# A change to a kernel

A Trainium2 kernel in raw Bass. Each change is traced through the code before it is run; then its result is given, and at the end why.

## The inputs

From the reference program:

~~~python
D_MODEL = 2048
BATCH = 1
SEQ = 256
DEPTH = 2
HEAD_DIM = 128
ATTN_WIDTH = D_MODEL // 2
N_HEADS_A = ATTN_WIDTH // HEAD_DIM
IDX_HEADS = 16
IDX_DIM = 64
INDEX_TOPK = 256
Q_BLOCK = 128
REL_BUCKETS = 32
REL_MAX_DIST = 128
CONV_CH = D_MODEL // 2
CONV_WIDTH = 31
POOL_WINDOWS = (2, 4, 8, 16)
POOL_GROUPS = len(POOL_WINDOWS)
POOL_CH = D_MODEL // POOL_GROUPS
N_GROUPS = 4
EXPERTS_PER_GROUP = 4
N_EXPERTS = N_GROUPS * EXPERTS_PER_GROUP
EXPERT_FF = D_MODEL // 4
INNER_TOPK = 2
IN_SPLITS = (ATTN_WIDTH, HEAD_DIM, HEAD_DIM, IDX_HEADS * IDX_DIM, IDX_DIM, IDX_HEADS, 2 * CONV_CH)
IN_WIDTH = sum(IN_SPLITS)
MIX_WIDTH = ATTN_WIDTH + CONV_CH
N_EVEN = (DEPTH + 1) // 2
N_ODD = DEPTH // 2
NORM_EPS = 1e-6
kernel_name = "dsa_conformer_pool_hmoe_hybrid"
_drawn_inputs = setup_inputs
def setup_inputs(seed: int = 0) -> dict:
    key = jax.random.key(seed)
    ks = jax.random.split(key, 24)
    def nrm(k, shape, scale):
        return jax.random.normal(k, shape, jnp.float32) * scale
    def gain(k, shape):
        return 1.0 + 0.05 * jax.random.normal(k, shape, jnp.float32)
    return {
        "x": nrm(ks[0], (BATCH, SEQ, D_MODEL), 1.0),
        "rel_bias": nrm(ks[1], (REL_BUCKETS, N_HEADS_A), 0.5),
        "mix_norm_e": gain(ks[2], (N_EVEN, D_MODEL)),
        "w_in_e": nrm(ks[3], (N_EVEN, D_MODEL, IN_WIDTH), D_MODEL ** -0.5),
        "q_norm_e": gain(ks[4], (N_EVEN, HEAD_DIM)),
        "k_norm_e": gain(ks[5], (N_EVEN, HEAD_DIM)),
        "conv_w_e": nrm(ks[6], (N_EVEN, CONV_WIDTH, CONV_CH), CONV_WIDTH ** -0.5),
        "conv_b_e": nrm(ks[7], (N_EVEN, CONV_CH), 0.02),
        "conv_ln_g_e": gain(ks[8], (N_EVEN, CONV_CH)),
        "conv_ln_b_e": nrm(ks[9], (N_EVEN, CONV_CH), 0.02),
        "w_out_e": nrm(ks[10], (N_EVEN, MIX_WIDTH, D_MODEL), MIX_WIDTH ** -0.5),
        "mix_norm_o": gain(ks[11], (N_ODD, D_MODEL)),
        "pool_w_o": nrm(ks[12], (N_ODD, POOL_GROUPS, POOL_CH, POOL_CH), POOL_CH ** -0.5),
        "pool_scale_o": gain(ks[13], (N_ODD, D_MODEL)),
        "ffn_norm": gain(ks[14], (DEPTH, D_MODEL)),
        "router_group_w": nrm(ks[15], (DEPTH, D_MODEL, N_GROUPS), D_MODEL ** -0.5),
        "router_group_b": nrm(ks[16], (DEPTH, N_GROUPS), 0.01),
        "router_expert_w": nrm(ks[17], (DEPTH, D_MODEL, N_EXPERTS), D_MODEL ** -0.5),
        "router_expert_b": nrm(ks[18], (DEPTH, N_EXPERTS), 0.01),
        "w_gate": nrm(ks[19], (DEPTH, N_EXPERTS, D_MODEL, EXPERT_FF), D_MODEL ** -0.5),
        "w_up": nrm(ks[20], (DEPTH, N_EXPERTS, D_MODEL, EXPERT_FF), D_MODEL ** -0.5),
        "w_down": nrm(ks[21], (DEPTH, N_EXPERTS, EXPERT_FF, D_MODEL), EXPERT_FF ** -0.5),
    }
def setup_inputs(seed=0):
    import zlib
    import numpy as np
    out = dict(_drawn_inputs(seed))
    spreads = {}
    factors = {'q_norm_e': 2.822,
     'k_norm_e': 2.755,
     'conv_ln_b_e': 3.107,
     'router_group_b': 3.613,
     'router_expert_b': 4.706}
    for name, (base, spread) in spreads.items():
        noise = np.random.default_rng([zlib.crc32(name.encode()), seed]).standard_normal(out[name].shape)
        drawn = base * np.exp(spread * noise) if base else spread * noise
        out[name] = __import__('jax').numpy.asarray(drawn.astype(out[name].dtype))
    for name, factor in factors.items():
        out[name] = (out[name] * factor).astype(out[name].dtype)
    return out
~~~

## The kernel

This version passes the check below. Parts that the changes do not touch are left out, as marked.

~~~python
from contextlib import ExitStack
import numpy as np
import concourse.bass as bass
from concourse import mybir
ALU = mybir.AluOpType
ACT = mybir.ActivationFunctionType
F32 = mybir.dt.float32
I32 = mybir.dt.int32
F32R = mybir.dt.float32r
X = mybir.AxisListType.X
P = 128
D = 2048
SEQ = 256
NT = SEQ // P
KC = D // P
HEADS, HD = 8, 128
# ... lines 17 to 20 left out
CC = CCH // P
PAD = TAPS - 1
WINDOWS = (2, 4, 8, 16)
NG, EPG = 4, 4
# ... lines 25 to 32 left out
IQ0 = 1280
IK0 = 2304
GA0 = 2384
# ... lines 36 to 42 stand in the diff
ROUND = NG * EPG * 12
PASS_BLOCKS = EPG * 12
# ... lines 45 to 50 left out
V_CB, V_LG, V_LB, V_QN, V_KN = 0, CC, 2 * CC, 3 * CC, 3 * CC + 1
# ... lines 52 to 65 left out
JOBS = mixer0_jobs()
JOB_AT = {name: i for i, (name, _) in enumerate(JOBS)}
BANKS = dict(JOBS)
# ... lines 69 to 73 left out
def owner_before(name, bank):
    before = [n for n, banks in JOBS[:JOB_AT[name]] if bank in banks]
# ... lines 76 to 81 left out
def build(nc, a):
    x_in, out = a["x"], a["out"]
    ctx = ExitStack()
    with ctx:
        def sb(name, shape, dt=F32):
            return ctx.enter_context(nc.sbuf_tensor(name, shape, dt))
        def sem(name):
            return ctx.enter_context(nc.semaphore(name))
        x_sb = sb("x_sb", [P, NT, D])
        xn = sb("xn", [P, NT * D])
        split_hi = sb("split_hi", [P, SPLITS, HALF], F32R)
        split_lo = sb("split_lo", [P, SPLITS, HALF], F32R)
        cat = sb("cat", [P, 4 * D], F32R)
        ring = sb("ring", [P, RING, BLK])
# ... lines 96 to 108 stand in the diff
        before = const_sb[:, P:2 * P]
        slot_no = const_sb[:, 2 * P:3 * P]
# ... lines 111 to 117 stand in the diff
            assert at + n <= WORK, (at, n)
            flat = work[:, at:at + n]
            if len(shape) == 2:
                flat = flat.rearrange("p (a b) -> p a b", b=shape[1])
# ... lines 122 to 127 stand in the diff
        conv, o = cut(o, CC, SEQ)
        iqT, o = cut(o, CC, SEQ)
        ikT, o = cut(o, SEQ)
        kT, o = cut(o, SEQ)
        v_sb, o = cut(o, NT, P)
        k_sb, o = cut(o, NT, P)
# ... lines 134 to 140 stand in the diff
        ksq, o = cut(o, 8)
        hsq, o = cut(o, NT, HEADS)
        hms, o = cut(o, NT, HEADS)
        hrs, o = cut(o, NT, HEADS)
# ... lines 145 to 152 stand in the diff
        mean_sb = il_relu[:, 0, 0:SEQ]
        rvar = top8[:, 0, 0:NT]
# ... lines 155 to 163 stand in the diff
            return [cat[:, at + i * a * b:at + (i + 1) * a * b].rearrange("p (a b) -> p a b", b=b) for i in range(2)]
        hT = cat_cut(0, KC, SEQ)
        convT = cat_cut(0, CC, SEQ)
        attnT = cat_cut(2 * D, HEADS, SEQ)
        dT = cat_cut(0, KC, SEQ)
# ... lines 169 to 181 stand in the diff
        pick, o3 = cut(o3, NT, P)
        comb_now, o3 = cut(o3, NT, EPG)
        comb_slot, o3 = cut(o3, EPG)
        lgt, o3 = cut(o3, NT, 20)
# ... lines 186 to 200 left out
        assert o3 <= GAIN_AT
        vec_rows = conv.rearrange("p a b -> p (a b)")[:, 0:3 * P].rearrange("p (a b) -> p a b", a=3)
        one_hot = conv.rearrange("p a b -> p (a b)")[0:BUCKETS, 512:1024]
        rel_sb = conv.rearrange("p a b -> p (a b)")[0:BUCKETS, 1024:1024 + HEADS]
        bias_row = conv.rearrange("p a b -> p (a b)")[0:HEADS, 1536:2048]
        npass_i = sb("npass_i", [P, 4], I32)
        ps = ctx.enter_context(nc.psum_tensor("ps", [P, 8, 512], F32))
        bias_dram = nc.dram_tensor("bias_dram", [HEADS, 512], F32, kind="Internal").ap()
        DVE_CHUNKS = ((0, 1), (4, 5))
        POOL_CHUNKS, SHARED_CHUNKS = (3, 2), (6, 7)
# ... lines 211 to 220 stand in the diff
        x_stored = sem("x_stored")
        down_started = sem("down_started")
# ... lines 223 to 229 left out
        xn_done = sem("xn_done")
        xT_done = sem("xT_done")
        xT_out = sem("xT_out")
# ... lines 233 to 266 left out
        mixer_in = [sem(f"mixer_in{s}") for s in range(RING)]
# ... lines 268 to 276 left out
        gain_in = sem("gain_in")
# ... lines 278 to 284 left out
        for l in range(2):
            moe.append({n: sem(f"{n}_{l}") for n in (
# ... lines 287 to 290 left out
            moe[l]["in"] = [sem(f"moe_in{l}_{s}") for s in range(RING)]
# ... lines 292 to 296 left out
        def kvi_block(kq):
            def parts(slot):
                out = []
                for h in range(2):
                    rows = slice(4 * kq + 2 * h, 4 * kq + 2 * h + 2)
                    mid, end = h * HALF + 2 * KVW, h * HALF + 2 * (KVW + IKW)
# ... lines 303 to 327 left out
        def unit_done(eng, l, p, e, kind):
            eng.wait_ge(moe[l]["used"], p * (2 * PASS_BLOCKS) + (8 * (UNITS.index((e, kind)) + 1) + SPLITS))
        def moe_slot(l, j):
            return (MOE0[l] + j) % RING
        def wait_for_job(eng, name):
            if name in STREAM_END:
                eng.wait_ge(mixer_used, STREAM_END[name])
            else:
                eng.wait_ge(job_done, job_number(name))
# ... lines 337 to 339 left out
        def emptied(name):
# ... lines 341 to 343 left out
            return {"a": (u_done, i + 1), "g": (th_done, i + 1), "flip": (bias_out, 1), "kvi": (k_scaled, 2), "iq": (iq_out, i + 1),
                    "kT": (kT_out, 1), "il": (relu_done, i + 1), "q": (qn_done, 2 * i + 2), "qT": (qT_out, i + 1),
# ... lines 346 to 351 stand in the diff
            for t in range(NT):
                sp.dma_start(x_sb[:, t, :], x_in[0, t * P:(t + 1) * P, :]).then_inc(x_loaded[t], 16)
            sp.dma_start(gain, a["mix_norm_e"].partition_broadcast(P)).then_inc(gain_in, 16)
            def small_loads():
                for dst, name in ((rel_sb, "rel_bias"), (one_hot, "one_hot")):
                    sp.dma_start(dst, a[name]).then_inc(rows_in, 16)
                row = lambda name, n: a[name][0].rearrange("(c p) -> c p", p=P)
                for at, src, n in ((V_CB, row("conv_b_e", CC), CC), (V_LG, row("conv_ln_g_e", CC), CC),
                                   (V_LB, row("conv_ln_b_e", CC), CC), (V_QN, a["q_norm_e"], 1),
                                   (V_KN, a["k_norm_e"], 1)):
                    sp.dma_start(vec_rows[at:at + n, 0, :], src).then_inc(rows_in, 16)
# ... lines 363 to 377 stand in the diff
                    small_loads()
                if b >= RING:
                    sp.wait_ge(mixer_lo, 2 * (b - RING + 1))
                for dst, src in parts(s):
                    sp.dma_start(dst, src).then_inc(mixer_in[s], 16)
            def load_moe(l, g, j):
                sp.dma_start(ring[:, moe_slot(l, j):moe_slot(l, j) + 1, :], moe_source(l, g, j)) \
                    .then_inc(moe[l]["in"][moe_slot(l, j)], 16)
            def stream_round(l, base):
                split = moe[l]["lo"]
                with sp.Fori(0, NG - 1) as g:
                    for j in range(RING, PASS_BLOCKS):
                        sp.wait_ge(split, g * (2 * PASS_BLOCKS) + 2 * (base + j - RING + 1))
                        if UNITS[j // 4] == (0, "d") and j % 4 == 0:
                            sp.sem_inc(down_started, 1)
                        load_moe(l, g, j)
                    for j in range(RING):
                        sp.wait_ge(split, g * (2 * PASS_BLOCKS) + 2 * (base + PASS_BLOCKS + j - RING + 1))
                        load_moe(l, g + 1, j)
                for j in range(RING, PASS_BLOCKS):
                    sp.wait_ge(split, 2 * ((NG - 1) * PASS_BLOCKS + base + j - RING + 1))
                    load_moe(l, NG - 1, j)
            for l in range(2):
                for j in range(RING):
                    owner = MOE0[l] + j - RING
                    if l == 0:
                        sp.wait_ge(mixer_lo, 2 * (owner + 1))
                    elif owner < POOL0:
                        sp.wait_ge(moe[0]["lo"], splits_more + 2 * (owner - MOE0[0] + 1))
                    else:
                        sp.wait_ge(pool_lo, 2 * (owner - POOL0 + 1))
                    load_moe(l, 0, j)
                stream_round(l, 0)
                sp.wait_ge(moe[l]["route_done"], 1)
                more = sp.value_load(npass_i[0:1, 2 * l + 1:2 * l + 2], min_val=0, max_val=NG)
                with sp.If(more > 0):
                    for j in range(RING):
                        sp.wait_ge(moe[l]["lo"], 2 * (ROUND + j - RING + 1))
                        load_moe(l, 0, j)
                    stream_round(l, ROUND)
                if l == 0:
                    splits_more = more * (2 * PASS_BLOCKS)
                    for g in range(NG):
                        sp.wait_ge(moe[0]["lo"], splits_more + 2 * (ROUND - RING + g + 1))
# ... lines 422 to 424 left out
                else:
                    for i in range(8):
                        t, b = i // 4, i % 4
                        sp.wait_ge(moe[1]["x_moved"], more * 8 + (8 * (NG - 1) + i + 2))
                        cols = slice(b * 512, (b + 1) * 512)
                        sp.dma_start(out[0, t * P:(t + 1) * P, cols], x_sb[:, t, cols]).then_inc(x_stored, 16)
            sp.wait_ge(x_stored, 16 * 8)
        @block.gpsimd
        def _(pool):
            def root(i):
                pool.wait_ge(sq_done, NT * (i + 1))
                nc.gpsimd.tensor_scalar(meansq[:, i], sumsq[:, i], 1.0 / D, EPS, ALU.mult, ALU.add) \
                    .then_inc(ms_done, 1)
                pool.wait_ge(ms_done, i + 1)
                nc.gpsimd.tensor_tensor(rstd[:, i], meansq[:, i], minus_half[:, 0:NT], ALU.pow) \
                    .then_inc(rstd_done, 1)
            def head_root(n, dst, tmp, src, width):
                nc.gpsimd.tensor_scalar(tmp, src, 1.0 / HD, EPS, ALU.mult, ALU.add).then_inc(head_ms, 1)
                pool.wait_ge(head_ms, n + 1)
                nc.gpsimd.tensor_tensor(dst, tmp, minus_half[:, 0:width], ALU.pow).then_inc(head_rs, 1)
# ... lines 445 to 447 left out
            def step(ins):
                ins.then_inc(pool_step, 1)
# ... lines 450 to 456 stand in the diff
                for w in range(first, last):
                    if w + 1 < last:
                        if w > first:
                            pool.wait_ge(pool_step, steps[0])
# ... lines 461 to 467 stand in the diff
            pool.wait_ge(vec_out, 1)
            for i in range(2):
                convolve(POOL_CHUNKS[0], 16 * i, (16, TAPS)[i])
                for t in range(NT):
                    pool.wait_ge(hsq_done, NT * i + t + 1)
                    heads = slice(4 * i, 4 * i + 4)
                    head_root(1 + NT * i + t, hrs[:, t, heads], hms[:, t, heads], hsq[:, t, heads], 4)
            convolve(POOL_CHUNKS[1], 0, TAPS)
            for n in range(SHARED_TAPS):
# ... lines 477 to 480 left out
                before = conv[:, c, :] if w else vec_sb[:, V_CB + c:V_CB + c + 1].to_broadcast([P, SEQ])
                step(nc.gpsimd.tensor_tensor(conv[:, c, :], products[n % 4], before, ALU.add))
            pool.wait_ge(ln_step, 4)
            nc.gpsimd.tensor_tensor(rstd_conv, rvar, minus_half[:, 0:NT], ALU.pow).then_inc(ln_pool, 1)
            def add_passes(l):
# ... lines 486 to 488 left out
                with pool.Fori(1, n) as p:
                    for i in range(8):
                        t, b = i // 4, i % 4
                        pool.wait_ge(m["staged"], (p - 1) * 8 + (i + 1))
                        cols = x_sb[:, t, b * 512:(b + 1) * 512]
                        nc.gpsimd.tensor_tensor(cols, stage[:, i % STAGES, :], cols, ALU.add).then_inc(m["x_moved"], 1)
# ... lines 495 to 500 left out
        def _(act):
# ... lines 502 to 511 left out
            def load_gain(i, row):
                act.wait_ge(xn_done, NT * i)
                act.dma_start(gain, row.partition_broadcast(P)).then_inc(gain_in, 16)
# ... lines 515 to 518 left out
            def split_to(end):
                for u in range(at[0], end):
                    b, n = u // 2, 2 * (KVW + IKW) if u // 2 in kvi_at else HALF
                    if u % 2 == 0:
                        act.wait_ge(mixer_in[b % RING], mixer_landed(b))
                    if u >= SPLITS:
                        act.wait_ge(mixer_used, u - SPLITS + 1)
                    copy(split_hi[:, u % SPLITS, 0:n], raw_half(b % RING, u % 2, n)).then_inc(mixer_hi, 1)
                at[0] = end
            def split_past(name, more):
                split_to(STREAM_END[name] + more)
# ... lines 530 to 541 left out
            copy(bias_row, ps[0:HEADS, 3, :]).then_inc(vec_out, 1)
# ... lines 543 to 555 left out
            act.dma_start(bias_up, bass.AP(tensor=bias_dram.tensor, offset=0,
                                           ap=[[1, P], [512, HEADS], [1, SEQ]])).then_inc(bias_loaded, 16)
# ... lines 558 to 570 left out
            copy(bias_sb.rearrange("p h s -> p (h s)"), ps[:, 2:6, :].rearrange("p b n -> p (b n)")).then_inc(bias_out, 1)
            split_past("iq1", 1)
            iq_copy(1)
            for i in range(12):
# ... lines 575 to 578 left out
                nc.scalar.activation(il_relu[:, i % 2, :], ps[:, BANKS[f"il{i}"][0], :], ACT.Relu).then_inc(relu_done, 1)
# ... lines 580 to 594 left out
            for i in range(4):
# ... lines 596 to 598 left out
                wait_job(f"qT{i}")
# ... lines 600 to 615 left out
            for i in range(6):
# ... lines 617 to 619 left out
                dst = pT0[:, i * 512:(i + 1) * 512] if i < 2 else pT1[:, (i - 2) // 2, (i % 2) * 512:(i % 2) * 512 + 512]
                copy(dst, ps[:, BANKS[f"pT{i}"][0], :]).then_inc(pT_out, 1)
# ... lines 622 to 631 left out
            for n in range(SHARED_TAPS):
                c, w = SHARED_CHUNKS[n % 2], n // 2
                if n >= len(products):
                    act.wait_ge(pool_step, POOL_STEPS + n - len(products) + 1)
                copy(products[n % 4], uT[:, c, w:w + SEQ], cw_sb[:, w * CC + c:w * CC + c + 1]).then_inc(tap_made, 1)
# ... lines 637 to 639 left out
            for h in range(2):
                act.wait_ge(ln_step, 2 + h)
                half = slice(4 * h, 4 * h + 4)
                nc.scalar.activation(vsq[:, half, :], conv[:, half, :], ACT.Square).then_inc(squared, 1)
            split_past("wa3", 4)
            def hi_of_conv(j):
                act.wait_ge(conv_done, j + 1)
                copy(convT[0][:, 2 * j:2 * j + 2, :], conv[:, 2 * j:2 * j + 2, :]).then_inc(conv_hi, 1)
            for j in range(4):
                act.wait_ge(ln_step, 5 + j)
                for c in (2 * j, 2 * j + 1):
                    last = nc.scalar.activation(conv[:, c, :], conv[:, c, :], ACT.Identity,
# ... lines 652 to 654 left out
                nc.scalar.activation(th_conv[:, 2 * j:2 * j + 2, :], conv[:, 2 * j:2 * j + 2, :], ACT.Tanh) \
# ... lines 656 to 659 left out
            load_gain(1, a["ffn_norm"][0:1, :])
            split_to(STREAM_END["wc3"])
            def moe_act(l):
                m = moe[l]
                norm(1 if l == 0 else 3)
                for q in range(0, 8, 2):
                    t, kq = q // 4, q % 4
                    act.wait_ge(xT_done, 8 * (1 + l) + q + 1)
                    copy(hT32[:, 4 * kq:4 * kq + 4, t * P:(t + 1) * P], ps[:, q, :].rearrange("p (k s) -> p k s", k=4)) \
                        .then_inc(xT_out, 1)
                def split(p, first, last):
                    for u in range(first, last):
                        if u % 2 == 0:
                            act.wait_ge(m["in"][moe_slot(l, u // 2)],
                                        p * (16 * PASS_BLOCKS // RING) + 16 * (u // 2 // RING + 1))
# ... lines 675 to 679 left out
                act.wait_ge(m["exp_in"], 2)
                nc.scalar.activation(ex_e, el, ACT.Exp).then_inc(m["exp_out"], 1)
# ... lines 682 to 689 stand in the diff
                        .then_inc(m["slots_hi"], 1)
                for q in range(4):
# ... lines 692 to 695 left out
                def one_pass(p, first_pass=False):
# ... lines 697 to 706 left out
                    for u in range(4, 19):
                        split(p, u, u + 1)
                        if not first_pass and u - 3 in SCATTER_AT:
# ... lines 710 to 713 left out
                            if i >= STAGES:
                                act.wait_ge(m["x_moved"], (p - 1) * 8 + (i - STAGES + 2))
                            copy(stage[:, i % STAGES, :], ps[:, BANK_Y + i % 4, :]).then_inc(m["staged"], 1)
# ... lines 717 to 740 left out
                    one_pass(p)
                unit_done(act, l, more + (NG - 1), EPG - 1, "d")
# ... lines 743 to 754 stand in the diff
                    act.wait_ge(mix_done, 2 * (u // 2 - 1))
                copy(split_hi[:, u % SPLITS, :], raw_half((POOL0 + u // 2) % RING, u % 2)).then_inc(pool_hi, 1)
            moe_act(1)
        @block.vector
        def _(dve):
            tt = nc.vector.tensor_tensor
            ts = nc.vector.tensor_scalar
            stt = nc.vector.scalar_tensor_tensor
            nc.vector.memset(minus_half[:], -0.5)
# ... lines 764 to 768 left out
            def norm(i, permuted):
                if i:
                    dve.wait_ge(x_ready, i)
                else:
# ... lines 773 to 785 stand in the diff
                    stt(out=dst, in0=src, scalar=rstd[:, i, t:t + 1], in1=by, op0=ALU.mult, op1=ALU.mult).then_inc(xn_done, 1)
            def low(dst, full, hi):
                return tt(dst, full, hi.bitcast(F32), ALU.subtract)
            def split_channels():
                for q in range(8):
                    t, kq = q // 4, q % 4
                    at = (slice(None), slice(4 * kq, 4 * kq + 4), slice(t * P, (t + 1) * P))
# ... lines 793 to 805 left out
            def convolve(first, last):
                for n in range(first, last):
# ... lines 808 to 812 left out
                    else:
                        dve.wait_ge(conv_step, n - 1)
                        stt(out=conv[:, c, :], in0=uT[:, c, w:w + SEQ], scalar=tap, in1=conv[:, c, :],
                            op0=ALU.mult, op1=ALU.add).then_inc(conv_step, 1)
# ... lines 817 to 828 left out
            def split_past(name, more, taps=0):
                split_to(STREAM_END[name] + more, taps)
            def gated_input(i):
# ... lines 832 to 834 left out
                stt(out=uT[:, 4 * i:4 * i + 4, PAD:PAD + SEQ], in0=th_glu, scalar=1.0,
                    in1=ps[:, first:first + 2, :].rearrange("p b (c s) -> p (b c) s", s=SEQ),
                    op0=ALU.add, op1=ALU.mult).then_inc(u_done, 1)
                dve.wait_ge(u_done, i + 1)
            def normalise_q(i):
                for t in range(NT):
                    dve.wait_ge(qsq_done, NT * i + t + 1)
                    nc.vector.tensor_reduce(hsq[:, t, 4 * i:4 * i + 4],
                                            qn[:, t, 512 * i:512 * i + 512].rearrange("p (h d) -> p h d", h=4),
                                            X, ALU.add).then_inc(hsq_done, 1)
# ... lines 845 to 853 left out
            for t in range(NT):
                ts(k_sb[:, t, :], ps[:, t, 0:P], ksq[:, 4 + t:5 + t], None, ALU.mult).then_inc(k_scaled, 1)
# ... lines 856 to 875 left out
            for r in range(TOPK // 8):
# ... lines 877 to 879 left out
                for t in range(NT):
                    S = (t + 1) * P
                    src = picked if r else score
                    if r:
                        dve.wait_ge(topk_step, n - 2)
                    nc.vector.max(top8[:, t, :], src[:, t, 0:S]).then_inc(topk_step, 1)
                    n += 1
                    dve.wait_ge(topk_step, n)
                    nc.vector.match_replace(picked[:, t, 0:S], top8[:, t, :], src[:, t, 0:S], TAKEN).then_inc(topk_step, 1)
# ... lines 889 to 895 left out
            for t in range(NT):
                S = (t + 1) * P
                stt(out=picked[:, t, 0:S], in0=picked[:, t, 0:S], scalar=NEG, in1=causal[:, SEQ - S:SEQ],
                    op0=ALU.add, op1=ALU.add).then_inc(topk_step, 1)
            split_past("q0", 1)
            dve.wait_ge(topk_step, n + 4)
            for t, (dst, src) in enumerate(((logits0, bias_sb[:, :, P:SEQ]), (bias_sb, bias_sb))):
                S = (t + 1) * P
                tt(dst, src, picked[:, t, 0:S].unsqueeze(1).to_broadcast([P, HEADS, S]), ALU.add).then_inc(logit_step, 1)
# ... lines 905 to 913 left out
            for t, (flat, lg) in enumerate(((flat0, logits0), (flat1, bias_sb))):
                wait_job(f"lg{t}")
                first, end = BANKS[f"lg{t}"][0], BANKS[f"lg{t}"][-1] + 1
                src = ps[:, first:end, :].rearrange("p b n -> p (b n)")
                stt(out=flat, in0=src, scalar=HD ** -0.5, in1=flat, op0=ALU.mult, op1=ALU.add).then_inc(logit_step, 1)
# ... lines 919 to 938 left out
            def add_x(n, t, bank):
                cols = x_sb[:, t, n * 512:(n + 1) * 512]
                tt(cols, ps[:, bank, :], cols, ALU.add).then_inc(x_added, 1)
# ... lines 942 to 945 left out
            for n in range(3):
                split_past(f"wa{n}", 2, 4)
                add_job(f"wa{n}")
            split_past("wa3", 0, 4)
            convolve(at[1], DVE_TAPS)
            wait_job("mean")
            ts(mean_sb, ps[:, BANKS["mean"][0], 0:SEQ], 1.0 / CCH, None, ALU.mult).then_inc(ln_step, 1)
            dve.wait_ge(ln_step, 1)
# ... lines 954 to 967 stand in the diff
                two = conv[:, 2 * j:2 * j + 2, :]
                tt(two, two, ps[:, BANKS["rstd"][0], 0:SEQ].unsqueeze(1).to_broadcast([P, 2, SEQ]), ALU.mult).then_inc(ln_step, 1)
            def silu(j):
                dve.wait_ge(th_conv_done, j + 1)
                two = conv[:, 2 * j:2 * j + 2, :]
                stt(out=two, in0=th_conv[:, 2 * j:2 * j + 2, :], scalar=1.0, in1=two, op0=ALU.add, op1=ALU.mult) \
                    .then_inc(conv_done, 1)
            def lo_of_conv(j):
                dve.wait_ge(conv_hi, j + 1)
                two = slice(2 * j, 2 * j + 2)
                low(convT[1][:, two, :], conv[:, two, :], convT[0][:, two, :]).then_inc(conv_lo, 1)
# ... lines 979 to 990 left out
            for n in range(4):
                split_past(f"wc{n}", min(2, 4 * (3 - n)))
                if n == 0:
                    dve.wait_ge(x_added, 8)
# ... lines 995 to 1001 stand in the diff
                turned_channels(1 + l)
                def split(p, first, last):
                    for u in range(first, last):
                        dve.wait_ge(m["hi"], p * (2 * PASS_BLOCKS) + (u + 1))
                        low(split_lo[:, u % SPLITS, :], raw_half(moe_slot(l, u // 2), u % 2), split_hi[:, u % SPLITS, :]) \
# ... lines 1007 to 1009 left out
                def chain(ins):
                    steps[0] += 1
                    ins.then_inc(m["route_step"], 1)
                    dve.wait_ge(m["route_step"], steps[0])
                def first_max(dst, src, val):
                    chain(nc.vector.tensor_reduce(val, src, X, ALU.max))
                    chain(tt(t4a, src, val.to_broadcast([P, NT, 4]), ALU.is_equal))
                    chain(tt(t4a, t4a, prio.unsqueeze(1).to_broadcast([P, NT, 4]), ALU.mult))
                    chain(nc.vector.tensor_reduce(gmax, t4a, X, ALU.max))
# ... lines 1019 to 1026 stand in the diff
                tick_off().then_inc(m["exp_in"], 1)
                dve.wait_ge(m["exp_out"], 1)
                chain(nc.vector.tensor_reduce(col(1), ex_g, X, ALU.add))
                chain(nc.vector.reciprocal(col(2), col(1)))
# ... lines 1031 to 1033 left out
                chain(tt(p4, lgt[:, :, NG:20].rearrange("p t (g e) -> p t g e", g=NG),
                         oneh.unsqueeze(3).to_broadcast([P, NT, NG, EPG]), ALU.mult))
                chain(nc.vector.tensor_reduce(el, prod.rearrange("p t (g e) -> p t e g", g=NG), X, ALU.add))
                first_max(sel1, el, col(3))
                chain(stt(out=t4b, in0=sel1, scalar=NEG, in1=el, op0=ALU.mult, op1=ALU.add))
# ... lines 1039 to 1077 left out
                def y_lo(p, b):
                    dve.wait_ge(m["y_hi"], p * 4 + (b + 1))
                    cols = slice(b * 512, (b + 1) * 512)
                    low(y[1][:, cols], ps[:, BANK_Y + b, :], y[0][:, cols]).then_inc(m["y_lo"], 1)
                def add_y(p, i):
                    t, b = i // 4, i % 4
                    dve.wait_ge(m["scattered"], p * 8 + (i + 1))
                    cols = x_sb[:, t, b * 512:(b + 1) * 512]
                    tt(cols, ps[:, BANK_Y + b, :], cols, ALU.add).then_inc(m["x_moved"], 1)
# ... lines 1087 to 1089 left out
                def one_pass(p, first_pass=False):
                    def gate(e):
                        dve.wait_ge(m["th_gate_done"], p * EPG + (e + 1))
                        stt(out=gated[:, e % 2, :], in0=th_gate[:, e % 2, :], scalar=1.0, in1=ps[:, e % 2, :],
                            op0=ALU.add, op1=ALU.mult).then_inc(m["gated_done"], 1)
# ... lines 1095 to 1145 left out
                    add_y(more + (NG - 1), i)
                dve.wait_ge(m["x_moved"], n * 8 + 1)
# ... lines 1148 to 1154 stand in the diff
                    .then_inc(pool_lo, 1)
            for u in range(SPLITS):
# ... lines 1157 to 1161 left out
            for i in range(8):
# ... lines 1163 to 1168 left out
                tt(mixed[:, i % 2, :], ps[:, i, :], scale_bc[:, g * 512:(g + 1) * 512], ALU.mult).then_inc(mix_step, 1)
                dve.wait_ge(mix_step, 2 * i + 1)
                cols = x_sb[:, t, g * 512:(g + 1) * 512]
                tt(cols, mixed[:, i % 2, :], cols, ALU.add).then_inc(mix_step, 1)
# ... lines 1173 to 1176 left out
        def _(pe):
            mm = nc.tensor.matmul
# ... lines 1179 to 1182 left out
            def turn_vectors():
# ... lines 1184 to 1188 left out
                mm(ps[0:HEADS, 3, :], rel_sb, one_hot, start=True, stop=True).then_inc(vec_done, 1)
            def turn_x(i, n):
                for q in range(8):
                    t, kq = q // 4, q % 4
                    if kq == 0:
                        pe.wait_ge(xn_done, NT * i + t + 1)
# ... lines 1195 to 1219 left out
            def channels_job(name, between=lambda q: None):
                start_job(name)
                for q in range(8):
                    between(q)
                    w = next_unit(2, 512)
                    for k in range(2):
                        first, end = q == 0 and k == 0, q == 7 and k == 1
# ... lines 1227 to 1241 left out
            def kvi_job():
                start_job("kvi")
                for q in range(8):
# ... lines 1245 to 1248 left out
                    for k in range(2):
                        first, end = q == 0 and k == 0, q == 7 and k == 1
# ... lines 1251 to 1387 left out
            out_job("wa3", attnT, beside_wa3)
            pe.wait_ge(conv_step, DVE_TAPS)
            pe.wait_ge(pool_step, POOL_STEPS + SHARED_TAPS)
            channel_sum("mean", conv, 1)
# ... lines 1392 to 1396 left out
            for t in range(NT):
                last = mm(ps[:, BANKS["rstd"][0], t * P:(t + 1) * P], ones[:], rstd_diag[:, t, :], start=True, stop=True)
            last.then_inc(job_done, 1)
# ... lines 1400 to 1413 stand in the diff
                mm(ps[:, BANK_T, 0:NG], before, oneh[:, 0, :], start=True, stop=True)
                mm(ps[:, BANK_T, 8:8 + NG], ones[:], oneh[:, 0, :], start=True, stop=False)
                mm(ps[:, BANK_T, 8:8 + NG], before, oneh[:, 1, :], start=False, stop=True)
                mm(ps[:, BANK_T, 16:16 + NG], ones[:], oneh[:, 0, :], start=True, stop=False)
                mm(ps[:, BANK_T, 16:16 + NG], ones[:], oneh[:, 1, :], start=False, stop=True).then_inc(m["rank_done"], 1)
                def gather(p, quads=range(4)):
                    pe.wait_ge(m["pick_ready"], p + 1)
                    for q in quads:
                        if q >= 2:
                            pe.wait_ge(m["gather_out"], p * 4 + (q - 1))
                        for k in range(4 * q, 4 * q + 4):
                            for t in range(NT):
                                last = mm(ps[:, GATHER_BANK[q], (k % 4) * P:(k % 4 + 1) * P],
# ... lines 1427 to 1502 left out
                    one_pass(p)
                for i in range(8):
# ... lines 1505 to 1511 stand in the diff
                   start=True, stop=False)
                last = mm(ps[:, bank, off + P:off + SEQ], xn[:, D + c * P:D + (c + 1) * P],
                          band[:, 1, g * SEQ + P:(g + 1) * SEQ], start=False, stop=True)
# ... lines 1515 to 1528 left out
def shape_constants():
    i = np.arange(P)
    before = (i[:, None] < i[None, :]).astype(np.float32)
# ... lines 1532 to 1543 left out
    band = np.zeros((SEQ, NG, SEQ), np.float32)
# ... lines 1545 to 1547 left out
    band = band.reshape(NT, P, NG * SEQ).transpose(1, 0, 2)
# ... lines 1549 to 1561 left out
~~~

## The check

Each version is built for the chip and then run in the instruction-level simulator with its race detector on. The run must end, and the outputs must be finite and agree with the reference within bounds. A version can fail by a data race, a semaphore race, a deadlock, NaN or inf, wrong values, a read of memory that it has not written, or a refusal by the build. The simulator fills memory that was never written with NaN and refuses most reads of bytes that still belong to an earlier tile.

## Change 1, to the kernel above

~~~diff
--- before.py
+++ after.py
@@ -36,7 +36,7 @@
 GG0 = 3408
 KVW = 256
 IKW = 80
-RING = 6
+RING = 8
 BLK = 4 * 512
 HALF = BLK // 2
 SPLITS = 4
@@ -96,13 +96,13 @@
         const_sb = sb("const_sb", [P, 4 * P + SEQ + 8])
         vec_sb = sb("vec_sb", [P, V_ROWS])
         cw_sb = sb("cw_sb", [P, CW_ROWS])
-        router_w = sb("router_w", [P, 2, KC, 20])
-        router_b = sb("router_b", [P, 2, 20])
+        router_w = sb("router_w", [P, KC, 20])
+        router_b = sb("router_b", [P, 20])
         ones = sb("ones", [P, P])
         sumsq = sb("sumsq", [P, 4, NT])
         meansq = sb("meansq", [P, 4, NT])
         rstd = sb("rstd", [P, 4, NT])
-        minus_half = sb("minus_half", [P, SEQ])
+        minus_half = sb("minus_half", [P, 8])
         tick = sb("tick", [P, 24])
         upside = const_sb[:, 3 * P + SEQ + 8:]
         ident = const_sb[:, 0:P]
@@ -111,7 +111,7 @@
         causal = const_sb[:, 3 * P:3 * P + SEQ]
         prio = const_sb[:, 3 * P + SEQ:3 * P + SEQ + 4]
         pickT = sb("pickT", [P, NT, P], F32R)
-        WORK = 13448
+        WORK = 9968
         work = sb("work", [P, WORK])
         def cut(at, *shape):
             n = int(np.prod(shape))
@@ -122,6 +122,7 @@
             if len(shape) == 3:
                 flat = flat.rearrange("p (a b c) -> p a b c", b=shape[1], c=shape[2])
             return flat, at + n
+        STAGES = 3
         GAIN_AT = CC * (PAD + SEQ) + CC * SEQ
         gain, _ = cut(GAIN_AT, D)
         uT, o = cut(0, CC, PAD + SEQ)
@@ -134,7 +135,8 @@
         ik2, o = cut(o, NT, P)
         iw_sb, o = cut(o, NT, IH)
         il_relu, o = cut(o, 2, 512)
-        tap_out, o = cut(o, 2, SEQ)
+        tap_out = k_sb.rearrange("p t d -> p (t d)").rearrange("p (i s) -> p i s", s=SEQ)
+        tap_out2 = ik2.rearrange("p t d -> p (t d)")
         score, o = cut(o, NT, SEQ)
         picked, o = cut(o, NT, SEQ)
         top8, o = cut(o, NT, 8)
@@ -145,8 +147,8 @@
         smax, o = cut(o, NT, HEADS)
         ssum, o = cut(o, NT, HEADS)
         srec, o = cut(o, NT, HEADS)
-        bias_sb, o = cut(o, HEADS, SEQ)
-        logits0, o = cut(o, HEADS, P)
+        bias_sb = xn[:, NT * HEADS * HD:].rearrange("p (h s) -> p h s", h=HEADS)
+        logits0 = il_relu.rearrange("p a b -> p (a b)").rearrange("p (h s) -> p h s", h=HEADS)
         bias_up = uT.rearrange("p a b -> p (a b)")[:, 0:HEADS * SEQ].rearrange("p (h s) -> p h s", h=HEADS)
         th_glu = logits0.rearrange("p h s -> p (h s)").rearrange("p (c s) -> p c s", s=SEQ)
         th_conv = uT.rearrange("p a b -> p (a b)")[:, 0:CC * SEQ].rearrange("p (h s) -> p h s", h=CC)
@@ -155,9 +157,9 @@
         rstd_conv = top8[:, 0, NT:2 * NT]
         rstd_diag = il_relu[:, 1, 0:SEQ].rearrange("p (t s) -> p t s", t=NT)
         vsq = iqT
-        products = [tap_out[:, 0, :], tap_out[:, 1, :], il_relu[:, 0, SEQ:], il_relu[:, 1, SEQ:]]
+        products = [tap_out[:, 0, :], tap_out2, il_relu[:, 0, SEQ:], il_relu[:, 1, SEQ:]]
         qn = xn[:, 0:NT * HEADS * HD].rearrange("p (t c) -> p t c", t=NT)
-        qT = xn[:, NT * HEADS * HD:].rearrange("p (h s) -> p h s", h=HEADS)
+        qT = iqT
         pT0 = qn.rearrange("p t c -> p (t c)")[:, 0:HEADS * P]
         pT1 = iqT.rearrange("p a b -> p (a b)").rearrange("p (s c) -> p s c", s=2)
         def cat_cut(at, a, b):
@@ -169,13 +171,12 @@
         hgT = cat_cut(0, KC, P)
         actT = cat_cut(2 * D, FC, P)
         y = [cat[:, (2 + i) * D:(3 + i) * D] for i in range(2)]
-        scale_bc, o2 = cut(8020, D)
-        band, o2 = cut(o2, NT, 4 * SEQ)
+        scale_bc = gain
+        next_gain, o2 = cut(0, D)
         mixed, o2 = cut(o2, 2, 512)
-        hT32, _ = cut(8020, KC, SEQ)
-        STAGES = 3
+        band, _ = cut(GAIN_AT + D + STAGES * 512, NT, 4 * SEQ)
+        hT32, _ = cut(0, KC, SEQ)
         stage, end = cut(GAIN_AT + D, STAGES, 512)
-        assert end <= 8020
         th_gate, o3 = cut(0, 2, 512)
         gated, o3 = cut(o3, 2, 512)
         act, o3 = cut(o3, 512)
@@ -211,10 +212,12 @@
         DVE_TAPS = 4 * TAPS
         POOL_STEPS = 2 * TAPS * len(POOL_CHUNKS)
         SHARED_TAPS = TAPS * len(SHARED_CHUNKS)
-        const_in = sem("const_in")
+        router_in = sem("router_in")
         rows_in = sem("rows_in")
         x_loaded = [sem(f"x_loaded{t}") for t in range(NT)]
         scale_in = sem("scale_in")
+        band_in = sem("band_in")
+        next_gain_in = sem("next_gain_in")
         bias_stored = sem("bias_stored")
         bias_loaded = sem("bias_loaded")
         bias_out = sem("bias_out")
@@ -346,6 +349,12 @@
                     "lg": (logit_step, 3 + 3 * i), "mean": (ln_step, 1), "var": (ln_step, 4), "rstd": (ln_step, 8),
                     "wa": (x_added, 2 * i + 2), "wc": (x_added, 2 * i + 10), "pT": (pT_out, i + 1),
                     "oT": (attn_lo, i + 1)}[kind]
+        def load_router(eng, l):
+            for cols, name in ((slice(0, NG), "group"), (slice(NG, 20), "expert")):
+                eng.dma_start(router_w[:, :, cols], a[f"router_{name}_w"][l].rearrange("(p k) g -> p k g", k=KC)) \
+                    .then_inc(router_in, 16)
+                eng.dma_start(router_b[:, cols], a[f"router_{name}_b"][l:l + 1, :].partition_broadcast(P)) \
+                    .then_inc(router_in, 16)
         block = ctx.enter_context(nc.Block())
         @block.sync
         def _(sp):
@@ -363,15 +372,7 @@
                 taps = a["conv_w_e"][0].rearrange("w (c p) -> (w c) p", p=P)
                 for h in range(2):
                     sp.dma_start(vec_rows[0:CW_HALF, 1 + h, :], taps[h * CW_HALF:(h + 1) * CW_HALF, :]).then_inc(rows_in, 16)
-                for l in range(2):
-                    sp.dma_start(router_w[:, l, :, 0:NG], a["router_group_w"][l].rearrange("(p k) g -> p k g", k=KC)) \
-                        .then_inc(const_in, 16)
-                    sp.dma_start(router_w[:, l, :, NG:20], a["router_expert_w"][l].rearrange("(p k) g -> p k g", k=KC)) \
-                        .then_inc(const_in, 16)
-                    sp.dma_start(router_b[:, l, 0:NG], a["router_group_b"][l:l + 1, :].partition_broadcast(P)) \
-                        .then_inc(const_in, 16)
-                    sp.dma_start(router_b[:, l, NG:20], a["router_expert_b"][l:l + 1, :].partition_broadcast(P)) \
-                        .then_inc(const_in, 16)
+                load_router(sp, 0)
             for b, parts in enumerate(mixer_blocks):
                 s = b % RING
                 if b == RING:
@@ -450,7 +451,7 @@
                 steps[0] += 1
             def convolve(c, first, last):
                 times = lambda w: step(nc.gpsimd.tensor_tensor(
-                    tap_out[:, w % 2, :], uT[:, c, w:w + SEQ],
+                    (tap_out[:, 0, :], tap_out2)[w % 2], uT[:, c, w:w + SEQ],
                     cw_sb[:, w * CC + c:w * CC + c + 1].to_broadcast([P, SEQ]), ALU.mult))
                 pool.wait_ge(u_done, c // 4 + 1)
                 times(first)
@@ -461,7 +462,7 @@
                         times(w + 1)
                     pool.wait_ge(pool_step, steps[0] - (w + 1 < last))
                     before = conv[:, c, :] if w else vec_sb[:, V_CB + c:V_CB + c + 1].to_broadcast([P, SEQ])
-                    step(nc.gpsimd.tensor_tensor(conv[:, c, :], tap_out[:, w % 2, :], before, ALU.add))
+                    step(nc.gpsimd.tensor_tensor(conv[:, c, :], (tap_out[:, 0, :], tap_out2)[w % 2], before, ALU.add))
                 pool.wait_ge(pool_step, steps[0])
             pool.wait_ge(kvi_out, 2)
             head_root(0, ksq[:, 4:6], ksq[:, 2:4], ksq[:, 0:2], 2)
@@ -682,8 +683,8 @@
                 act.wait_ge(m["route_done"], 1)
                 if l == 0:
                     load_gain(2, a["mix_norm_o"])
-                    act.dma_start(scale_bc, a["pool_scale_o"][0:1, :].partition_broadcast(P)).then_inc(scale_in, 16)
-                    act.dma_start(band, a["band"]).then_inc(scale_in, 16)
+                    act.dma_start(band, a["band"]).then_inc(band_in, 16)
+                    load_router(act, 1)
                 def slots_hi(p, q):
                     act.wait_ge(m["gathered"], p * 4 + (q + 1))
                     copy(hgT[0][:, 4 * q:4 * q + 4, :], ps[:, GATHER_BANK[q], :].rearrange("p (k s) -> p k s", k=4)) \
@@ -743,12 +744,14 @@
                 y_hi()
             moe_act(0)
             norm(2)
+            act.dma_start(next_gain, a["ffn_norm"][1:2, :].partition_broadcast(P)).then_inc(next_gain_in, 16)
+            act.wait_ge(xn_done, NT * 3)
+            act.dma_start(scale_bc, a["pool_scale_o"][0:1, :].partition_broadcast(P)).then_inc(scale_in, 16)
             for u in range(2 * NG):
                 if u == SPLITS:
                     for i in range(8):
                         act.wait_ge(dT_done, i + 1)
                         copy(dT[0][:, 2 * i:2 * i + 2, :], ps[:, i, :].rearrange("p (c s) -> p c s", c=2)).then_inc(pooled_hi, 1)
-                    load_gain(3, a["ffn_norm"][1:2, :])
                 if u % 2 == 0:
                     act.wait_ge(pool_in[u // 2], 16)
                 if u >= SPLITS:
@@ -773,13 +776,16 @@
                     dve.wait_ge(x_loaded[0], 16)
                 stt(out=xn[:, 0:D], in0=x_sb[:, 0, :], scalar=1.0, in1=x_sb[:, 0, :], op0=ALU.mult, op1=ALU.mult,
                     accum_out=sumsq[:, i, 0:1]).then_inc(sq_done, 1)
-                dve.wait_ge(gain_in, 16 * (i + 1))
+                if i == 3:
+                    dve.wait_ge(next_gain_in, 16)
+                else:
+                    dve.wait_ge(gain_in, 16 * (i + 1))
                 dve.wait_ge(rstd_done, i + 1)
                 dve.wait_ge(sq_done, NT * (i + 1))
                 if i == 0:
                     dve.wait_ge(x_loaded[1], 16)
                 for t in range(NT):
-                    dst, src, by = xn[:, t * D:(t + 1) * D], x_sb[:, t, :], gain
+                    dst, src, by = xn[:, t * D:(t + 1) * D], x_sb[:, t, :], next_gain if i == 3 else gain
                     if permuted:
                         dst = dst.rearrange("p (k j) -> p k j", k=KC)
                         src, by = [z.rearrange("p (j k) -> p k j", k=KC) for z in (src, by)]
@@ -954,14 +960,13 @@
             for h in range(2):
                 half = conv[:, 4 * h:4 * h + 4, :]
                 tt(half, half, mean_sb.unsqueeze(1).to_broadcast([P, 4, SEQ]), ALU.subtract).then_inc(ln_step, 1)
-            split_past("wa3", 3)
+            split_past("wa3", 4)
             wait_job("var")
             ts(rvar, ps[:, BANKS["var"][0], 0:NT], 1.0 / CCH, EPS, ALU.mult, ALU.add).then_inc(ln_step, 1)
             dve.wait_ge(ln_pool, 1)
             for t in range(NT):
                 ts(rstd_diag[:, t, :], ident, rstd_conv[:, t:t + 1], None, ALU.mult).then_inc(diag_done, 1)
             add_job("wa3")
-            split_past("wa3", 4)
             def scale_conv(j):
                 if j == 0:
                     wait_job("rstd")
@@ -995,7 +1000,6 @@
                 add_job(f"wc{n}")
             dve.wait_ge(x_added, 16)
             tick_off().then_inc(x_ready, 1)
-            dve.wait_ge(const_in, 16 * 8)
             def moe_dve(l):
                 m = moe[l]
                 norm(1 if l == 0 else 3, True)
@@ -1019,8 +1023,9 @@
                     chain(tt(dst, t4a, gmax.to_broadcast([P, NT, 4]), ALU.is_equal))
                 col = lambda i: stat[:, i, :].unsqueeze(2)
                 dve.wait_ge(m["router_done"], 1)
+                dve.wait_ge(router_in, 16 * 4 * (l + 1))
                 src = ps[:, 2, 0:64].rearrange("p (t c) -> p t c", t=NT)[:, :, 0:20]
-                chain(tt(lgt, src, router_b[:, l, :].unsqueeze(1).to_broadcast([P, NT, 20]), ALU.add))
+                chain(tt(lgt, src, router_b[:].unsqueeze(1).to_broadcast([P, NT, 20]), ALU.add))
                 glog = lgt[:, :, 0:NG]
                 chain(nc.vector.tensor_reduce(col(0), glog, X, ALU.max))
                 chain(tt(oneh, glog, col(0).to_broadcast([P, NT, NG]), ALU.subtract))
@@ -1148,7 +1153,7 @@
                 tick_off().then_inc(x_ready, 1)
             moe_dve(0)
             norm(2, False)
-            dve.wait_ge(scale_in, 32)
+            dve.wait_ge(scale_in, 16)
             def pool_split(u):
                 dve.wait_ge(pool_hi, u + 1)
                 low(split_lo[:, u % SPLITS, :], raw_half((POOL0 + u // 2) % RING, u % 2), split_hi[:, u % SPLITS, :]) \
@@ -1400,14 +1405,14 @@
             out_job("wc0", convT, lambda q: pe.wait_ge(conv_lo, q + 1))
             for n in range(1, 4):
                 out_job(f"wc{n}", convT)
-            pe.wait_ge(const_in, 16 * 8)
             def moe_pe(l):
                 m = moe[l]
                 pe.sem_inc(m["used"], SPLITS)
                 turn_x(1 if l == 0 else 3, 1 + l)
+                pe.wait_ge(router_in, 16 * 4 * (l + 1))
                 for t in range(NT):
                     for k in range(KC):
-                        last = mm(ps[:, 2, 32 * t:32 * t + 20], hT32[:, k, t * P:(t + 1) * P], router_w[:, l, k, :],
+                        last = mm(ps[:, 2, 32 * t:32 * t + 20], hT32[:, k, t * P:(t + 1) * P], router_w[:, k, :],
                                   start=(k == 0), stop=(k == KC - 1))
                 last.then_inc(m["router_done"], 1)
                 pe.wait_ge(m["rank_in"], 1)
@@ -1505,7 +1510,7 @@
                     scatter(more + (NG - 1), i, True)
             moe_pe(0)
             pe.wait_ge(xn_done, NT * 3)
-            pe.wait_ge(scale_in, 32)
+            pe.wait_ge(band_in, 16)
             for c in range(KC):
                 bank, off, g = c // 2, (c % 2) * SEQ, c // 4
                 mm(ps[:, bank, off:off + SEQ], xn[:, c * P:(c + 1) * P], band[:, 0, g * SEQ:(g + 1) * SEQ],
~~~

### Trace

1. Hunks in order.
 - `RING` goes from 6 to 8: ring slots and every `% RING`.
 - `router_w` and `router_b` lose the layer axis; `minus_half` shrinks to 8 columns.
 - `WORK` becomes 9968.
 - `tap_out` and `tap_out2` alias `k_sb` and `ik2`. `bias_sb` aliases the upper half of `xn`, `logits0` aliases `il_relu`, `qT` aliases `iqT`.
 - `scale_bc` is `gain`; `next_gain` is at 0, `mixed` after it, `band` after `stage`, `hT32` at 0.
 - `const_in` gives way to `router_in`; `band_in` and `next_gain_in` are new. `load_router` runs once per layer.
 - Pool tap names follow. In act, the band and router loads follow `route_done`; the `next_gain` and `scale_bc` loads follow `norm(2)`; `load_gain(3)` goes.
 - DVE `norm(3)` reads `next_gain`; `split_past("wa3", 4)` moves earlier; waits on `router_in`, `scale_in` 16 and `band_in` replace old ones.

2. Offsets in `work`, in floats. `uT` is 8*286 = 2288 and `conv` is 2048, so `GAIN_AT` is 4336. `gain` and `iqT` both cover 4336..6384. Then `ikT` ends at 6640, `kT` 6896, `v_sb` 7152, `k_sb` 7408, `ik2` 7664, `iw_sb` 7696, `il_relu` 8720, `score` 9232, `picked` 9744, `top8` 9760; the small ones end at 9864. `stage` is 6384..7920 and `band` 7920..9968. The largest end equals `WORK`, so `assert at + n <= WORK` holds.

3. Is there space? The ring adds 16384 bytes, `work` gives back 13920, `minus_half` 992, the router tensors 1360: net growth is 112 bytes. Printed tensors: `x_sb`, `xn`, two splits at 16384 each, `cat` 32768, ring 65536, work 39872, giving 203712. `const_sb` adds 3104 and the remaining ones about 4.2 KB, near 211050. The Trainium skill's SBUF page gives about 208 KiB usable, 212992 bytes. The total fits, with the hidden row constants only small.

4. Do the ring counts still divide? A pass is 48 blocks, and 48/8 = 6 loads per slot, so `16 * PASS_BLOCKS // RING` = 96 is exact. A trip: j = 8 waits for `lo` 2, j = 47 for 80; the refill j = 0 waits for 2*(48 - 7) = 82, and j = 7 for 96. The `(0, "d")` signal needs a multiple of four at or above `RING`; if that unit is third, j = 8 is the first trip and is still included. `UNITS` is left out, so its index is not settled here. At l = 1, owners run from MOE0[1]-8; the branch on `POOL0` splits them between `moe[0]["lo"]` and `pool_lo`. No fault appears.

5. Router reload. Layer 0 gives 4 increments of 16, and both readers wait for 64. `load_router(act, 1)` is issued after `route_done`, which follows `router_done` and the DVE chain reading `router_b`. Both 64 waits have therefore passed before the second four loads can count; layer 1 waits for the full 128. The overwrite and the count are both ordered.

6. `minus_half` slices printed are `0:NT` and `0:width` with widths 2 and 4. Eight columns suffice.

7. `band` is loaded after `route_done` of layer 0, when `score`, `picked` and `top8` are finished mixer buffers; PE waits for `band_in` 16. `scale_bc` is loaded into `gain` after `act.wait_ge(xn_done, NT * 3)`, thus after both `norm(2)` reads of `gain`; DVE waits for `scale_in` 16 before mixing. Both close.

8. `split_past("wa3", 4)` before `wait_job("var")`: could it hang? The four units need `mixer_used` up to the end of wa3 and `mixer_hi` from act. Act splits them after the two squares, which need `ln_step` 3, already issued by DVE. PE runs all of `out_job("wa3", ...)` before `channel_sum("mean", conv, 1)` and var. Nothing there needs `ln_step` 4, so no cycle is seen.

9. Mixer aliases. `qT` goes into `iqT` after act has waited for the il jobs in its own program, and `pT1` goes into it after the logits exist, so `qT` has then been read. For `tap_out`, Pool needs `vec_out` and `u_done` 1 before overwriting `k_sb`; whether the kT transposes precede that rests on the job order, which is left out. The same holds for `th_glu` against `il_relu`. Neither is decided by printed lines.

10. `hT32` at 0..4096 against the o3 buffers (`th_gate`, `gated`, `lgt`, below 4336). `lgt` is written after `dve.wait_ge(m["router_done"], 1)`, whose increment is on PE's last `hT32` matmul. That overlap closes for the printed writers.

11. `hT32` against `next_gain` (0..2048) and `mixed` (2048..3072). `next_gain` arrives by DMA after layer 0 is over, and DVE waits for `next_gain_in` 16. Its reads are the two trips of `for t in range(NT)` in `norm(3)`: each `stt` takes `by = next_gain`, all 2048 columns, and increments `xn_done` to 7 (t = 0) and 8 (t = 1).

12. When does `hT32` get written in layer 1? PE's `turn_x(3, 2)`, at q = 0, has t = 0 and waits for `xn_done` NT*3 + 0 + 1 = 7. It needs only the first tile. Its transposes raise `xT_done` to 17. Act at q = 0 waits `act.wait_ge(xT_done, 8 * (1 + l) + q + 1)` = 17 and copies into `hT32[:, 0:4, 0:128]`, that is columns 0..127, 256..383, 512..639 and 768..895 of `work`. All lie in `next_gain`.

13. Is DVE's t = 1 `stt` finished by then? It reads those very columns and signals `xn_done` 8. PE asks for 8 only at q = 4. Act's wait for 17 follows 7 alone. The printed act wait `xn_done, NT * 3` means 6, and the `load_gain(3)` removed also waited for 6. Act's own `norm(3)` work feeds the sums that precede both `stt`s, so it cannot supply the missing order. The transpose lines after 1194 are left out; the printed condition `kq == 0` is what ties PE to the tiles.

14. Does DVE order help? Its own odd-q copies in `turned_channels` come after its `stt`s, but act is another engine; the Trainium skill's overview says engines run in parallel and synchronise only through semaphores. So act's write and DVE's read of `next_gain` are unordered. At l = 0 the gain is at 4336, outside `hT32`, so only layer 1 is hit. Act's q = 2 copy writes channels 8..11, columns 2048 up, in `mixed`, whose reads ended before `norm(3)`; that one is harmless.

15. Other letters: a late read could also spoil values of the second tile, but the unordered pair is met first by the race detector. The undecided aliases of step 9 could add another race earlier, of the same class. The forecast is a data race on `next_gain`/`hT32` in the second MoE layer, between DVE's second `norm(3)` scaling and act's first copy; the residual doubt is a hidden wait in the transpose code.

Verdict before the run: it fails with a data race (chance of passing: 9 in 100).

### Result

The version failed with a data race.

~~~text
RaceCondition: Single-core race (core 0)
WRITE(work) without proper synchronization with prior op READ(work) which is DVE instruction #957, but this WRITE is only synchronized with DVE instructions through #956.
Prior Instruction I-6511 : DVE TensorScalarPtr out=[dt.float32@xn_set+2048:[[4096, 128], [1, 2048]]] in=[dt.float32@x_sb_set+2048:[[4096, 128], [1, 16], [16, 128]], dt.float32@rstd_set+7:[[8, 128], [1, 1]], dt.float32@work_set:[[9968, 128], [1, 16], [16, 128]]] op0=AluOpType.mult reverse0=False op1=AluOpType.mult reverse1=False apply_transpose=False is_tensor_scalar_addr=False is_scalar_tensor_tensor=True is_tensor_tensor_scan=False negate_second_output=False  update:S[xn_done]++1
Current Instruction I-3895 : ACT Activation wait:S[xT_done]>=17 out=[dt.float32@work_set:[[9968, 128], [256, 4], [1, 128]]] in=[dt.float32@ps_set:[[4096, 128], [1, 512]], 0, 1, 0] func=ActivationFunctionType.Copy  update:S[xT_out]++1
~~~

## Trying a fix

Steps 12 to 14 found this: DVE #957, the second `stt` with `rstd_set+7`, still reads `next_gain` while ACT's copy, at `xT_done` 17, knows DVE through #956. PE must await `xn_done` 8 before turning, which also orders DVE's own copies.

~~~diff
--- before.py
+++ after.py
@@ -1409,4 +1409,6 @@
                 m = moe[l]
                 pe.sem_inc(m["used"], SPLITS)
+                if l == 1:
+                    pe.wait_ge(xn_done, NT * 4)
                 turn_x(1 if l == 0 else 3, 1 + l)
                 pe.wait_ge(router_in, 16 * 4 * (l + 1))
~~~

Every layer 1 transpose now follows both reads of `next_gain`, so `xT_done` 17 carries that order to ACT and DVE. The second `stt` needs the sums, `rstd_done` and the gain, no transpose of that layer, so no cycle arises. No space or count changes. The remaining risk is a fault further on in layer 1, such as the ring of eight or the reloaded router; layer 0 ran the same code without a report. Chance of passing: 88 in 100.

The patched version passed the check.

The pass confirms that PE's wait for the second scaling closes the reported pair; the patched version was not run on a chip. That `xT_done` 17 comes from those transposes rests on left-out lines of `turn_x`; the pass agrees with it. The first tile's transposes give up their overlap with the second scaling. For the reported pair "PE must await" is too strong: ACT could wait before its copies instead. Whether DVE's own copies, which follow its reads in its queue, need a wait as well was not tested alone.

## Why change 1 failed

The Trainium skill's overview gives the rule: engines synchronise only through semaphores. In the passing kernel `hT32` began at 8020 and `gain` spanned 4336 to 6383, so early copying was harmless. The strided read visits every part of the gain throughout, so on a chip an early copy could replace gain values that tile 1 has still to read; not run.

The trace in hindsight. Steps 12 and 13 decided it. The recounts hold: 9968 columns, 112 bytes of growth, 203712 bytes for the large tensors, 82 and 96 in the refill.

Step 13 left the transpose lines open; the message settles that they add no wait covering the second `stt`. Step 4 (`UNITS`) and step 9 (job order for `k_sb` and `il_relu`) rested on left-out lines. The patched version keeps those lines unchanged and passes, so in the simulator they raise no fault. Step 14 named DVE's own copies only as coming after its reads and found the open pair on act. Beside that pair, step 15 named the aliases of step 9 only as possible races.

To carry over. When a buffer is moved onto one read by a per-tile loop, check that the writer is ordered after the last read of the bytes it overwrites, across engines by its semaphore chain; a count that releases work after the first tile is enough only where later tiles do not read those bytes.
